# A change to a kernel

A Trainium2 kernel in raw Bass. Each change is traced through the code before it is run; then its result is given, and at the end why.

## The inputs

From the reference program:

~~~python
D_MODEL = 1024
BATCH = 1
SEQ = 512
DEPTH = 2
DEC_BATCH = 8
DEC_SEQ = 8
PAST_LEN = 4096
PAGE_SIZE = 128
N_MIXERS = 2
N_HEADS = 4
DK = D_MODEL // 8
DV = D_MODEL // 4
QK_W = N_HEADS * DK
V_W = N_HEADS * DV
CONV_W = 4
GATE_RANK = 16
GLA_NORMALIZER = 16.0
D_FF = ((8 * D_MODEL // 3 + 255) // 256) * 256
MLSTM_CHUNK = 64
GLA_CHUNK = 32
N_MLSTM = (DEPTH + 1) // 2
N_GLA = DEPTH // 2
EPS = 1e-6
kernel_name = 'hybrid_mlstm_gla_macaron_step'
_drawn_inputs = setup_inputs
def setup_inputs(seed: int = 0) -> dict:
    key = jax.random.key(seed)
    ks = jax.random.split(key, 24)
    nrm = lambda k, shape, s: jax.random.normal(k, shape, jnp.float32) * s
    mlstm_in_w = 2 * QK_W + 2 * V_W + 2 * N_HEADS
    gla_in_w = 2 * QK_W + 2 * V_W + GATE_RANK
    f_bias = jnp.linspace(3.0, 6.0, N_HEADS, dtype=jnp.float32)[None, :] + nrm(ks[15], (N_MLSTM, N_HEADS), 0.01)
    return {
        'x_prompt': nrm(ks[0], (BATCH, SEQ, D_MODEL), 1.0),
        'x_sample': nrm(ks[1], (DEC_BATCH, DEC_SEQ, D_MODEL), 1.0),
        'state_mlstm_C': nrm(ks[2], (N_MLSTM, DEC_BATCH, N_HEADS, DK, DV), 0.5),
        'state_mlstm_n': nrm(ks[3], (N_MLSTM, DEC_BATCH, N_HEADS, DK), 0.5),
        'state_mlstm_m': nrm(ks[4], (N_MLSTM, DEC_BATCH, N_HEADS), 0.5),
        'state_mlstm_conv': nrm(ks[5], (N_MLSTM, DEC_BATCH, CONV_W - 1, 2 * QK_W), 1.0),
        'state_gla_S': nrm(ks[6], (N_GLA, DEC_BATCH, N_HEADS, DK, DV), 0.5),
        'norm_w': 1.0 + nrm(ks[7], (DEPTH, 3, D_MODEL), 0.02),
        'final_norm_w': 1.0 + nrm(ks[8], (D_MODEL,), 0.02),
        'ffn_w_gate': nrm(ks[9], (DEPTH, 2, D_MODEL, D_FF), D_MODEL ** -0.5),
        'ffn_w_up': nrm(ks[10], (DEPTH, 2, D_MODEL, D_FF), D_MODEL ** -0.5),
        'ffn_w_down': nrm(ks[11], (DEPTH, 2, D_FF, D_MODEL), D_FF ** -0.5),
        'mlstm_w_in': nrm(ks[12], (N_MLSTM, D_MODEL, mlstm_in_w), D_MODEL ** -0.5),
        'mlstm_conv_w': nrm(ks[13], (N_MLSTM, CONV_W, 2 * QK_W), CONV_W ** -0.5),
        'mlstm_conv_b': nrm(ks[14], (N_MLSTM, 2 * QK_W), 0.01),
        'mlstm_b_i': nrm(ks[16], (N_MLSTM, N_HEADS), 0.1),
        'mlstm_b_f': f_bias,
        'mlstm_hnorm_w': 1.0 + nrm(ks[17], (N_MLSTM, V_W), 0.02),
        'mlstm_w_out': nrm(ks[18], (N_MLSTM, V_W, D_MODEL), V_W ** -0.5),
        'gla_w_in': nrm(ks[19], (N_GLA, D_MODEL, gla_in_w), D_MODEL ** -0.5),
        'gla_w_a2': nrm(ks[20], (N_GLA, GATE_RANK, QK_W), GATE_RANK ** -0.5),
        'gla_b_a': nrm(ks[21], (N_GLA, QK_W), 0.01),
        'gla_hnorm_w': 1.0 + nrm(ks[22], (N_GLA, V_W), 0.02),
        'gla_w_out': nrm(ks[23], (N_GLA, V_W, D_MODEL), V_W ** -0.5),
    }
def setup_inputs(seed=0):
    import zlib
    import numpy as np
    out = dict(_drawn_inputs(seed))
    spreads = {}
    factors = {'final_norm_w': 2.995, 'mlstm_hnorm_w': 3.27, 'gla_b_a': 8.0, 'gla_hnorm_w': 6.328}
    for name, (base, spread) in spreads.items():
        noise = np.random.default_rng([zlib.crc32(name.encode()), seed]).standard_normal(out[name].shape)
        drawn = base * np.exp(spread * noise) if base else spread * noise
        out[name] = __import__('jax').numpy.asarray(drawn.astype(out[name].dtype))
    for name, factor in factors.items():
        out[name] = (out[name] * factor).astype(out[name].dtype)
    return out
~~~

## The kernel

This version passes the check below. Parts that the changes do not touch are left out, as marked.

~~~python
import concourse.bass as bass
from concourse import mybir
from contextlib import ExitStack
import numpy as np
D_MODEL = 1024
SEQ, DEC_BATCH, DEC_SEQ = 512, 8, 8
N_HEADS, DK, DV = 4, 128, 256
CONV_W = 4
GATE_RANK = 16
GLA_NORMALIZER = 16.0
D_FF = 2816
EPS = 1e-6
P = 128
SAMPLE = DEC_BATCH * DEC_SEQ
TOK = SAMPLE + SEQ
HALF_TOK = TOK // 2
KT_X = D_MODEL // P
GROUPS = ((0, 8), (8, 8), (16, 6))
N_CH = SEQ // P
TT = 1 + N_CH
# ... lines 21 to 26 left out
QK_SCALE = DK ** -0.5
D_MAX = 1e12
N_NORMS = 7
SSQ_LAST = 4 * (N_NORMS - 1)
def schedule():
    out, pair, hidden, seven = [], 0, 0, 0
    for layer in range(2):
        for part in ("a", "mixer", "b"):
            norm = 3 * layer + ("a", "mixer", "b").index(part)
            if part == "mixer":
                for kind, pairs in (("QK", 4), ("MIX", 8), ("OUT", 4)):
                    out.append(dict(kind=kind, pairs=pairs, base=pair, mixer=layer, norm=norm, k=KT_X))
                    pair += pairs
                continue
# ... lines 41 to 48 stand in the diff
    return out, pair
PHASES, N_PAIRS = schedule()
def constants():
    s, t = np.arange(P)[:, None], np.arange(P)[None, :]
    ident = np.eye(P, dtype=np.float32)
    ones = np.ones((P, P), np.float32)
# ... lines 55 to 67 left out
C_ID, C_ONE, C_CAUSAL, C_CAUSAL_S = 0, P, 2 * P, 3 * P
# ... lines 69 to 73 left out
GATES = F_AT + N_HEADS
# ... lines 75 to 82 left out
UNIT = KT_X // 2 * P
# ... lines 84 to 87 left out
def program(nc, io):
# ... lines 89 to 91 left out
    with ctx:
        def sb(name, shape, dt=f32):
            return ctx.enter_context(nc.sbuf_tensor(name, shape, dt))
        def sem(name):
            return ctx.enter_context(nc.semaphore(name))
# ... lines 97 to 99 left out
        raw = sb("raw", [P, 4, KT_X * P])
        w_hi, w_lo = sb("w_hi", [P, 4, KT_X * P], f32r), sb("w_lo", [P, 4, KT_X * P], f32r)
# ... lines 102 to 106 left out
        th_hi = inner.enter_context(nc.sbuf_tensor("th_hi", [P, 4, 4, HALF_TOK], f32r))
# ... lines 108 to 110 left out
        rstd = sb("rstd", [P, TOK])
        rstd_tok = sb("rstd_tok", [P, TT])
        norm_w = sb("norm_w", [P, N_NORMS, KT_X])
# ... lines 114 to 136 left out
        conv_buf = inner.enter_context(nc.sbuf_tensor("conv_buf", [P, 4, CONV_ALL], f32))
        inner.close()
        th_lo = inner.enter_context(nc.sbuf_tensor("th_lo", [P, 4, 4, HALF_TOK], f32r))
# ... lines 140 to 147 left out
        ps = ctx.enter_context(nc.psum_tensor("ps", [P, 8, 512], f32))
        ident, ones = cst[:, C_ID:C_ID + P], cst[:, C_ONE:C_ONE + P]
# ... lines 150 to 155 left out
        def T(i):
            return scratch[:, i, :]
        def T2(i):
            return scratch[:, i:i + 2, :]
        def cut2(ap):
            return ap.rearrange("p (c n) -> p c n", c=2)
# ... lines 162 to 165 left out
        def bcast_mid(ap, n):
            return ap.unsqueeze(1).to_broadcast([ap.shape[0], n, ap.shape[1]])
# ... lines 168 to 187 left out
        def half_of(ap, c):
            return ap[..., c * HALF_TOK:(c + 1) * HALF_TOK]
        def late_weights(tensor, pp, blk, n):
            at = (2 * (pp - 2) + blk) * n
            return tensor[:, :, :].rearrange("p k n -> p (k n)")[:, at:at + n]
        def unit(buf, half, u):
# ... lines 194 to 206 stand in the diff
        norm_in, const_in, state_in, state_out, out_done = (sem(n) for n in (
            "norm_in", "const_in", "state_in", "state_out", "out_done"))
        hi_done, lo_done, pe_done, psum_free = (sem(n) for n in ("hi_done", "lo_done", "pe_done", "psum_free"))
        tg_ready, silu_done, h_ready, hh_done, hl_ready = (sem(n) for n in (
            "tg_ready", "silu_done", "h_ready", "hh_done", "hl_ready"))
# ... lines 212 to 217 stand in the diff
            sem(n) for n in ("pre_ready", "tap_done", "conv_ready", "tail_done", "silu_qk", "og_done",
                             "gate_hi_done", "gate_lo_done"))
        gates_done, gates_copied, rz_ready, rz_exp, rexp_ready, rexp_done, cols_done, cols_ready = (
            sem(n) for n in ("gates_done", "gates_copied", "rz_ready", "rz_exp", "rexp_ready", "rexp_done",
                             "cols_done", "cols_ready"))
        rows_out, bc_in, scores_done, ktok_done, e_ready, e_exp, qw_ready, ktok_ready, att_ready = (
            sem(n) for n in ("rows_out", "bc_in", "scores_done", "ktok_done", "e_ready", "e_exp", "qw_ready",
                             "ktok_ready", "att_ready"))
        u_done, states_ready, qn_ready, num_done, den_abs, den_ready, den_sq, ht_ready = (sem(n) for n in (
            "u_done", "states_ready", "qn_ready", "num_done", "den_abs", "den_ready", "den_sq", "ht_ready"))
        hsq_done, hsum_done, hvar_ready, hr_ready, y_ready, y_hi, y_lo, state_ready = (sem(n) for n in (
            "hsq_done", "hsum_done", "hvar_ready", "hr_ready", "y_ready", "y_hi", "y_lo", "state_ready"))
        lq_ready, lvl_done = ([sem(f"{n}{i}") for i in range(2)] for n in ("lq_ready", "lvl_done"))
        alow_ready, z_done, z_taken, dln_done, dsum_ready, dec_ready = (
            sem(n) for n in ("alow_ready", "z_done", "z_taken", "dln_done", "dsum_ready", "dec_ready"))
        mx_done, mx_free, rt_done, rt_taken = (sem(n) for n in ("mx_done", "mx_free", "rt_done", "rt_taken"))
        zero_done, keys_b_done, hsq_sum, vs_hi_done, vs_lo_done, pool_chain = (
            sem(n) for n in ("zero_done", "keys_b_done", "hsq_sum", "vs_hi_done", "vs_lo_done", "pool_chain"))
        att_zero, stage_done, stage_taken = sem("att_zero"), sem("stage_done"), sem("stage_taken")
        num_s_done, ht_s_ready, hsq_s_done, us_half, st_half = (sem(n) for n in (
            "num_s_done", "ht_s_ready", "hsq_s_done", "us_half", "st_half"))
        fsum_done = sem("fsum_done")
        final_ready, dve_chain, act_chain = sem("final_ready"), sem("dve_chain"), sem("act_chain")
# ... lines 241 to 244 left out
        def _(sp):
# ... lines 246 to 254 left out
            def load_mix(pair, mixer, first):
                for blk in range(2):
                    s = 2 * (pair % 2) + blk
                    sp.wait_ge(lo_done, 2 * pair + blk - 3)
                    sp.dma_start(raw[:, s, :], io["w_mix"][32 * mixer + first + blk, :, :]).then_inc(raw_full[s], 16)
            def load(ph, i, s, first=False):
                n = 2 * ph["base"] + 4 * i + s
                if not first:
                    sp.wait_ge(lo_done, n - 3)
                sp.dma_start(raw[:, s, 0:ph["k"] * P],
                             block_source(ph, i, s).rearrange("o p n -> p (o n)")).then_inc(raw_full[s], 16)
            def state_load(mixer, h):
                src, u = io["state_c"] if mixer == 0 else io["state_g"], N_HEADS * mixer + h
                if u:
                    sp.wait_ge(state_out, 32 * u)
                sp.dma_start(state_s[:, :, :], src[:, h, :, :].rearrange("b k v -> k b v")).then_inc(state_in, 16)
            def state_store(mixer, h):
                dst_s, dst_p = (io["c_s"], io["c_p"]) if mixer == 0 else (io["s_s"], io["s_p"])
                sp.wait_ge(state_ready, N_HEADS * mixer + h + 1)
                sp.dma_start(dst_s[:, h, :, :].rearrange("b k v -> k b v"), state_s[:, :, :]).then_inc(state_out, 16)
                sp.dma_start(dst_p[h, :, :], state[:, N_CH - 1, :]).then_inc(state_out, 16)
# ... lines 276 to 360 left out
            sp.wait_ge(state_out, 32 * 2 * N_HEADS)
            sp.wait_ge(out_done, 16 * (3 + 2 * KT_X))
        @block.tensor
        def _(pe):
# ... lines 365 to 385 left out
            def feature_pair(ph, i, half):
# ... lines 387 to 389 left out
                for blk in range(2):
                    slot = 2 * half + blk
                    pe.wait_ge(lo_done, 2 * pair + blk + 1)
# ... lines 393 to 402 left out
            def seven_pair(ph, i, half):
                m = 2 * i + half
                pair, w, b = ph["base"] + m, ph["seven"] + m, 4 * half
                even, odd = (lambda buf, k: buf[:, 2 * k, :]), (lambda buf, k: buf[:, 2 * k + 1, :])
                def product(u, bank, right, first):
                    for k in range(KT_X // 2):
                        ws = slice(k * P, (k + 1) * P)
                        wh, wl = unit(w_hi, half, u)[:, ws], unit(w_lo, half, u)[:, ws]
                        xh, xl = right(k)
                        for j, (left, b_) in enumerate(((wh, xh), (wh, xl), (wl, xh))):
                            ins = nc.tensor.matmul(ps[:, bank, FIRST], left, b_, start=first and k == 0 and j == 0,
                                                   stop=k == KT_X // 2 - 1 and j == 2, skip_group_check=True)
                    return ins
                def x_tiles(pick, c):
# ... lines 417 to 457 stand in the diff
                if consumer:
                    iteration(0, first_norm=True, bank_wait=ph["base"] > 0)
                    with pe.Fori(1, ph["pairs"] // 2) as i:
                        iteration(i)
                else:
                    with pe.Fori(0, ph["pairs"] // 2) as i:
                        iteration(i)
            def pairwise(bank, bank_s, left, right):
                for c in range(N_CH):
                    ts = slice(SAMPLE + c * P, SAMPLE + (c + 1) * P)
# ... lines 468 to 880 left out
            def last_down(ph):
# ... lines 882 to 900 left out
                early, last = range(ph["k"] - 1), range(ph["k"] - 1, ph["k"])
                pe.wait_ge(psum_free, base - 1)
                pe.wait_ge(hl_ready, ph["hidden"] - 1)
                piece(0, early)
                piece(1, early)
                pe.wait_ge(hl_ready, ph["hidden"])
                piece(0, last).then_inc(pe_done, 1)
                piece(1, last).then_inc(pe_done, 1)
                for j in range(2, 8):
                    pe.wait_ge(psum_free, base + j - 2)
                    piece(j, range(ph["k"])).then_inc(pe_done, 1)
# ... lines 912 to 927 left out
        def _(act):
            chain = [0]
            def own(ins):
                chain[0] += 1
                ins.then_inc(act_chain, 1)
                act.wait_ge(act_chain, chain[0])
            def split(ph, i, half, first=False):
                pair = ph["base"] + 2 * i + half
                if not first:
                    act.wait_ge(pe_done, pair - 1)
                for blk in range(2):
                    slot = 2 * half + blk
                    act.wait_ge(raw_full[slot], 8 * (pair - half) + 16)
                    nc.scalar.activation(w_hi[:, slot, :], raw[:, slot, :], ACT.Copy).then_inc(hi_done, 1)
            def split_next(j, i, half):
                ph = PHASES[j]
                if half == 0:
                    split(ph, i, 1, first=j == 0 and i is 0)
                elif isinstance(i, int) and 2 * i + 2 == ph["pairs"]:
                    if j + 1 < len(PHASES):
                        split(PHASES[j + 1], 0, 0)
                else:
                    split(ph, i + 1, 0)
            def unit_high(half, u, src):
                return nc.scalar.activation(by_tile(unit(w_hi, half, u)), src, ACT.Copy)
            def weights_high(ph, i, half):
# ... lines 954 to 996 stand in the diff
                nc.scalar.activation(h_hi[:, bass.ds(m, 1), :].rearrange("p o t -> p (o t)"), T(2), ACT.Copy)\
                    .then_inc(hh_done, 1)
            def t_high(ph, pp):
                n = 8 * ph["ffn"] + 2 * pp
                act.wait_ge(t_ready, n + 1)
                nc.scalar.activation(xn_hi[:, 2 * pp:2 * pp + 2, :], T2(3), ACT.Copy).then_inc(t_hi_done, 1)
# ... lines 1003 to 1008 left out
            def squares(norm, pp):
                if pp >= 2:
                    act.wait_ge(ssq_done, 4 * norm + pp - 1)
                nc.scalar.activation(T2(5) if pp == 0 else T2(3), x[:, 2 * pp:2 * pp + 2, :], ACT.Square)\
                    .then_inc(sq_done, 1)
# ... lines 1014 to 1049 stand in the diff
                        weights_high(PHASES[j + 1], 0, 0)
                        sums_high(PHASES[j + 1], 0, 0)
                    else:
                        split_next(j, pp // 2, pp % 2)
                    if ph["group"] == 0:
# ... lines 1055 to 1063 left out
            def gates_copy(mixer):
                act.wait_ge(gates_done, mixer + 1)
                n, dst = (GATES, T(8)) if mixer == 0 else (GATE_RANK, T(2))
                nc.scalar.activation(two(dst[0:n, :]), ps[0:n, 4:6, 0:HALF_TOK], ACT.Copy).then_inc(gates_copied, 1)
            def mlstm_conv(base):
                def first_tap(m):
# ... lines 1070 to 1075 left out
                    buf, w = conv_buf[:, m % 4, :], m // 2 + N_HEADS * (m % 2)
# ... lines 1077 to 1082 left out
                def silu(m):
                    act.wait_ge(conv_ready, m + 1)
                    dst, out = (kt if m % 2 else qt)[:, m // 2, :], conv_out_at(m)
                    nc.scalar.activation(samples(dst), conv_seq(out)[:, :, 0:DEC_SEQ], ACT.Silu)
                    nc.scalar.activation(dst[:, SAMPLE:TOK], out[:, CONV_P:CONV_OUT], ACT.Silu).then_inc(silu_qk, 1)
# ... lines 1088 to 1336 left out
        def _(pool):
            G = nc.gpsimd
            G.memset(vs_lo[SAMPLE:P, :].bitcast(f32), 0.0).then_inc(zero_done, 1)
            for u in range(2 * N_HEADS):
# ... lines 1341 to 1349 left out
                G.tensor_copy(k_hl[0:SAMPLE, :], k_tok_s[:, :]).then_inc(pool_chain, 1)
# ... lines 1351 to 1361 left out
                nc.gpsimd.tensor_tensor(T(5), T(5), T(6), ALU.add).then_inc(hsq_sum, 1)
        @block.vector
        def _(dve):
            V = nc.vector
            chain = [0]
            def own(ins):
                chain[0] += 1
                ins.then_inc(dve_chain, 1)
                dve.wait_ge(dve_chain, chain[0])
            def split(ph, i, half):
                pair = ph["base"] + 2 * i + half
                for blk in range(2):
                    slot = 2 * half + blk
                    dve.wait_ge(hi_done, 2 * pair + blk + 1)
                    V.tensor_tensor(w_lo[:, slot, :], raw[:, slot, :], w_hi[:, slot, :].bitcast(f32),
                                    ALU.subtract).then_inc(lo_done, 1)
            def split_next(j, i, half):
                ph = PHASES[j]
                if half == 0:
                    split(ph, i, 1)
                elif isinstance(i, int) and 2 * i + 2 == ph["pairs"]:
                    if j + 1 < len(PHASES):
                        split(PHASES[j + 1], 0, 0)
                else:
                    split(ph, i + 1, 0)
            def unit_low(half, u, src):
                return V.tensor_tensor(by_tile(unit(w_lo, half, u)), src, by_tile(unit(w_hi, half, u)).bitcast(f32),
                                       ALU.subtract)
            def sum_3(ph, i, half):
                pair = ph["base"] + 2 * i + half
                for blk in range(2):
# ... lines 1393 to 1426 stand in the diff
                dve.wait_ge(psum_free, ph["base"] + m + 1)
                dve.wait_ge(hh_done, ph["hidden"] + m + 1)
# ... lines 1429 to 1473 stand in the diff
                even, odd = T(3), T(4)
                if pp:
                    dve.wait_ge(t_lo_done, n)
                own(V.tensor_tensor(T2(3), xn_hi[:, xs, :].bitcast(f32), xn_lo[:, xs, :].bitcast(f32), ALU.add))
                V.tensor_tensor(T2(3), T2(3), bcast_mid(rstd[:, :], 2), ALU.mult).then_inc(t_ready, 1)
                dve.wait_ge(t_ready, n + 1)
                own(V.tensor_tensor(T(5)[:, FIRST], even[:, SECOND], even[:, FIRST], ALU.subtract))
                V.tensor_tensor(T(6)[:, FIRST], odd[:, SECOND], even[:, SECOND], ALU.subtract)
                own(V.tensor_tensor(T(5)[:, SECOND], odd[:, SECOND], T(5)[:, FIRST], ALU.subtract))
                V.tensor_tensor(T(6)[:, SECOND], odd[:, FIRST], T(5)[:, SECOND], ALU.subtract).then_inc(t_ready, 1)
                dve.wait_ge(t_hi_done, n + 1)
                V.tensor_tensor(xn_lo[:, xs, :], T2(3), xn_hi[:, xs, :].bitcast(f32), ALU.subtract)\
# ... lines 1486 to 1493 stand in the diff
                dve.wait_ge(xn_hi_done, KT_X * norm + m + 1)
                V.scalar_tensor_tensor(xn_lo[:, m, :], x[:, m, :], norm_w[:, norm, m:m + 1],
                                       xn_hi[:, m, :].bitcast(f32), ALU.mult, ALU.subtract).then_inc(xn_ready, 1)
            def add_squares(norm, pp):
                dve.wait_ge(sq_done, 4 * norm + pp + 1)
                if pp:
                    if pp > 1:
                        dve.wait_ge(ssq_done, 4 * norm + pp - 1)
                    V.tensor_tensor(T2(5), T2(5), T2(3), ALU.add).then_inc(ssq_done, 1)
                if pp == 3:
# ... lines 1504 to 1510 stand in the diff
                norm_variance()
                dve.wait_ge(rstd_ready, n + 1)
            def evac_g(ph, i, half):
                m = 2 * i + half
                q = ph["plain"] + m
                pair = ph["base"] + m
                b = 4 * half
                V.tensor_tensor(cut2(T(0)), ps[:, b:b + 2, 0:HALF_TOK], cut2(rstd[:, :]), ALU.mult)\
                    .then_inc(tg_ready, 1)
                V.tensor_tensor(cut2(T(1)), ps[:, b + 2:b + 4, 0:HALF_TOK], cut2(rstd[:, :]), ALU.mult)\
                    .then_inc(psum_free, 1)
                dve.wait_ge(psum_free, pair + 1)
                dve.wait_ge(silu_done, q + 1)
                V.tensor_tensor(T(2), T(0), T(1), ALU.mult).then_inc(h_ready, 1)
                dve.wait_ge(hh_done, ph["hidden"] + m + 1)
                hh = h_hi[:, bass.ds(m, 1), :].rearrange("p o t -> p (o t)").bitcast(f32)
                V.tensor_tensor(h_lo[:, bass.ds(m, 1), :].rearrange("p o t -> p (o t)"), T(2), hh, ALU.subtract)\
# ... lines 1528 to 1555 stand in the diff
                xs = x[:, 2 * pp:2 * pp + 2, :].rearrange("p m (c n) -> p (m c) n", c=2)
                ins = V.scalar_tensor_tensor(xs, ps[:, b:b + 4, 0:HALF_TOK], scale, xs, ALU.mult, ALU.add)
                ins.then_inc(psum_free, 1)
                if final:
                    dve.wait_ge(psum_free, ph["base"] + pp + 1)
# ... lines 1561 to 1572 stand in the diff
                        for n in ((0, 1), (2,), (3,), ())[pp]:
                            t_sums(ph, n)
                    add_to_x(ph, pp, 0.5, final=ph["last"])
                    if ph["last"]:
# ... lines 1577 to 1626 left out
            def before_conv(m):
                b, buf = 4 * (m // 2 % 2) + 2 * (m % 2), conv_buf[:, m % 4, :]
# ... lines 1629 to 1676 left out
            def gla_qk(j, ph):
                for pp in range(4):
# ... lines 1679 to 1686 left out
                    for blk in range(2):
                        b = 4 * (pp % 2) + 2 * blk
                        dst, scale = (kt[:, pp, :], 1.0) if blk else (qt[:, pp, :], QK_SCALE)
# ... lines 1690 to 1765 left out
            def mlstm_mix(j, ph):
                def split_at(idx):
                    split(ph, idx // 2, idx % 2)
                def take_columns():
                    dve.wait_ge(cols_done, 1)
                    src = ps[:, 7, 0:8 * TT].rearrange("p (t n) -> p t n", n=8)
# ... lines 1772 to 2089 left out
def kernel(**inputs):
# ... lines 2091 to 2141 left out
    for group in (arrays, small):
# ... lines 2143 to 2150 left out
    for name, shape in outs.items():
        io[name] = nc.dram_tensor("out_" + name, shape, mybir.dt.float32, kind="ExternalOutput").ap()
    io["rows"] = nc.dram_tensor("rows_all", (3, N_HEADS, TOK), mybir.dt.float32).ap()
# ... lines 2154 to 2163 left out
~~~

## The check

Each version is built for the chip and then run in the instruction-level simulator with its race detector on. The run must end, and the outputs must be finite and agree with the reference within bounds. A version can fail by a data race, a semaphore race, a deadlock, NaN or inf, wrong values, a read of memory that it has not written, or a refusal by the build. The simulator fills memory that was never written with NaN and refuses most reads of bytes that still belong to an earlier tile.

## Change 1, to the kernel above

~~~diff
--- before.py
+++ after.py
@@ -41,8 +41,9 @@
             ffn = 2 * layer + (part == "b")
             for g, (k0, k) in enumerate(GROUPS):
                 out.append(dict(kind="G", pairs=k, base=pair, ffn=ffn, norm=norm, k=KT_X, k0=k0,
-                                group=g, hidden=hidden, seven=seven, plain=hidden - seven))
-                pair, hidden, seven = pair + k, hidden + k, seven + (k if g else 0)
+                                group=g, hidden=hidden, seven=seven - (0 if g else 2), plain=2 * ffn,
+                                scaled=6 * ffn - 2))
+                pair, hidden, seven = pair + k, hidden + k, seven + (k if g else k - 2)
                 out.append(dict(kind="D", pairs=4, base=pair, ffn=ffn, norm=norm, k=k, k0=k0,
                                 group=g, hidden=hidden, last=g == len(GROUPS) - 1))
                 pair += 4
@@ -194,13 +195,20 @@
             return buf[:, 2 * half + u // 2, u % 2 * UNIT:(u % 2 + 1) * UNIT]
         def raw_tiles(half, blk, odd):
             return raw[:, 2 * half + blk, :].rearrange("p (k o n) -> p k o n", o=2, n=P)[:, :, odd, :]
+        def units_03(buf, half):
+            return buf[:, 2 * half:2 * half + 2, :].rearrange("p s n -> p (s n)")                .rearrange("p (u k n) -> p u k n", u=4, n=P)[:, 0:4:3, :, :]
+        def units_12(buf, half):
+            return buf[:, 2 * half:2 * half + 2, :].rearrange("p s n -> p (s n)")[:, UNIT:3 * UNIT]                .rearrange("p (u n) -> p u n", n=UNIT)
+        def gate_tiles(half):
+            return raw[:, 2 * half, :].rearrange("p (k o n) -> p o k n", o=2, n=P)
         def by_tile(ap):
             return ap.rearrange("p (k n) -> p k n", n=P)
         def step(i, half):
             return (i, 1) if half == 0 else (i + 1, 0)
-        S1, S2, S3, S4 = (T(t)[:, 0:UNIT] for t in (8, 9, 7, 6))
+        S1, S2, S3, S4 = (T(t)[:, 0:UNIT] for t in (9, 8, 7, 6))
+        S32 = T2(7)[:, :, 0:UNIT]
         FIRST, SECOND = slice(0, HALF_TOK), slice(HALF_TOK, TOK)
-        P1_COPY, U2_COPY, U4_COPY = T(3)[:, FIRST], T(3)[:, SECOND], T(4)[:, FIRST]
+        P7_COPY = T(3)[:, FIRST]
         PIECES = ((0, CUT), (CUT, TOK))
         raw_full = [sem(f"raw_full{s}") for s in range(4)]
         x_in = [sem(f"x_in{i}") for i in range(4)]
@@ -212,6 +220,8 @@
         sum_ready, unit_hi, unit_lo, product_done, copy_done, part_ready, gate_done = (sem(n) for n in (
             "sum_ready", "unit_hi", "unit_lo", "product_done", "copy_done", "part_ready", "gate_done"))
         t_ready, t_hi_done, t_lo_done = (sem(n) for n in ("t_ready", "t_hi_done", "t_lo_done"))
+        even_ready, u_sum, u_hi_done, u_lo_done, gate_ready, up_ready = (sem(n) for n in (
+            "even_ready", "u_sum", "u_hi_done", "u_lo_done", "gate_ready", "up_ready"))
         xn_hi_done, sq_done, xn_ready, ssq_done, var_ready, rstd_ready = (sem(n) for n in (
             "xn_hi_done", "sq_done", "xn_ready", "ssq_done", "var_ready", "rstd_ready"))
         pre_ready, tap_done, conv_ready, tail_done, silu_qk, og_done, gate_hi_done, gate_lo_done = (
@@ -417,41 +427,42 @@
                     return lambda k: (half_of(pick(xn_hi, k), c), half_of(pick(xn_lo, k), c))
                 def t_tiles(t):
                     return lambda k: (th_hi[:, t, k, :], th_lo[:, t, k, :])
-                pe.wait_ge(t_lo_done, 8 * (ph["ffn"] + 1))
-                pe.wait_ge(unit_lo, 5 * w + 1)
+                if ph["group"]:
+                    pe.wait_ge(t_lo_done, 8 * (ph["ffn"] + 1))
+                else:
+                    pe.wait_ge(u_lo_done, 4 * (ph["ffn"] + 1))
+                pe.wait_ge(lo_done, 2 * pair + 1)
                 product(0, b + 1, x_tiles(even, 0), True).then_inc(product_done, 1)
-                pe.wait_ge(lo_done, 2 * pair + 1)
-                product(1, b, x_tiles(odd, 0), True).then_inc(product_done, 1)
-                pe.wait_ge(unit_lo, 5 * w + 2)
-                pe.wait_ge(copy_done, 3 * w + 1)
+                pe.wait_ge(unit_lo, 3 * w + 1)
+                product(1, b + 3, t_tiles(2), True).then_inc(product_done, 1)
+                pe.wait_ge(copy_done, 4 * w + 1)
                 product(2, b + 1, t_tiles(1), False).then_inc(product_done, 1)
-                pe.wait_ge(unit_lo, 5 * w + 3)
-                product(3, b + 2, t_tiles(2), True).then_inc(product_done, 1)
-                pe.wait_ge(unit_lo, 5 * w + 4)
-                pe.wait_ge(copy_done, 3 * w + 2)
+                product(3, b, x_tiles(odd, 0), False).then_inc(product_done, 1)
+                pe.wait_ge(unit_lo, 3 * w + 2)
+                pe.wait_ge(copy_done, 4 * w + 3)
                 product(0, b + 1, t_tiles(0), False).then_inc(product_done, 1)
                 pe.wait_ge(lo_done, 2 * pair + 2)
-                product(1, b + 3, t_tiles(3), True).then_inc(product_done, 1)
-                pe.wait_ge(unit_lo, 5 * w + 5)
-                pe.wait_ge(copy_done, 3 * w + 3)
+                product(1, b + 2, t_tiles(3), False).then_inc(product_done, 1)
+                pe.wait_ge(unit_lo, 3 * w + 3)
+                pe.wait_ge(copy_done, 4 * w + 4)
                 return product(2, b + 1, x_tiles(odd, 1), False)
             def token_sums(norm):
                 pe.wait_ge(ssq_done, 4 * (norm + 1))
                 if norm == 0:
                     pe.wait_ge(const_in, CONST_ALL)
                 for j in range(3):
-                    ins = nc.tensor.matmul(ps[:, j, HALF_TOK:HALF_TOK + 192], ones, T(5)[:, 192 * j:192 * (j + 1)],
+                    ins = nc.tensor.matmul(ps[:, 2 * j + 1, HALF_TOK:HALF_TOK + 192], ones, T(5)[:, 192 * j:192 * (j + 1)],
                                            start=True, stop=True)
                 return ins
             def phase(ph):
                 consumer = ph["kind"] == "G" and ph["group"] == 0
-                seven = ph["kind"] == "G" and ph["group"] > 0
+                seven = ph["kind"] == "G"
                 def iteration(i, first_norm=False, bank_wait=True):
                     for half in range(2):
                         pair = ph["base"] + 2 * i + half
                         if bank_wait:
                             pe.wait_ge(psum_free, pair - 1)
-                        ins = (seven_pair if seven else feature_pair)(ph, i, half)
+                        ins = (seven_pair if seven and not first_norm else feature_pair)(ph, i, half)
                         if first_norm and half == 0:
                             ins = token_sums(ph["norm"])
                         ins.then_inc(pe_done, 1)
@@ -954,43 +965,47 @@
                 pair = ph["base"] + 2 * i + half
                 act.wait_ge(pe_done, pair - 1)
                 act.wait_ge(raw_full[2 * half], 8 * (pair - half) + 16)
-                unit_high(half, 0, raw_tiles(half, 0, 0)).then_inc(unit_hi, 1)
-                unit_high(half, 1, raw_tiles(half, 0, 1)).then_inc(hi_done, 1)
+                nc.scalar.activation(units_03(w_hi, half), gate_tiles(half), ACT.Copy).then_inc(hi_done, 1)
             def sums_high(ph, i, half):
-                w = ph["seven"] + 2 * i + half
-                act.wait_ge(sum_ready, 4 * w + 3)
-                unit_high(half, 2, by_tile(S2)).then_inc(unit_hi, 1)
-                unit_high(half, 3, by_tile(S3)).then_inc(unit_hi, 1)
-            def product_copy(dst, half):
-                return nc.scalar.activation(dst, ps[:, 4 * half + 1, FIRST], ACT.Copy).then_inc(copy_done, 1)
+                act.wait_ge(sum_ready, 4 * (ph["seven"] + 2 * i + half) + 3)
+                nc.scalar.activation(units_12(w_hi, half), S32, ACT.Copy).then_inc(unit_hi, 1)
+            def product_copy(dst, half, bank):
+                return nc.scalar.activation(dst, ps[:, 4 * half + bank, FIRST], ACT.Copy).then_inc(copy_done, 1)
             def seven_start(ph, i, half):
-                w = ph["seven"] + 2 * i + half
-                act.wait_ge(product_done, 6 * w + 1)
-                product_copy(P1_COPY, half)
-                unit_high(half, 0, by_tile(S1)).then_inc(unit_hi, 1)
+                act.wait_ge(product_done, 6 * (ph["seven"] + 2 * i + half) + 1)
+                product_copy(ps[:, 4 * half, FIRST], half, 1)
+                if ph["group"] == 0:
+                    unit_high(half, 0, by_tile(S1)).then_inc(unit_hi, 1)
             def seven_rest(j, ph, i, half, last):
                 pair, w = ph["base"] + 2 * i + half, ph["seven"] + 2 * i + half
+                if ph["group"]:
+                    unit_high(half, 0, by_tile(S1)).then_inc(unit_hi, 1)
                 act.wait_ge(product_done, 6 * w + 2)
+                product_copy(P7_COPY, half, 3)
                 act.wait_ge(raw_full[2 * half + 1], 8 * (pair - half) + 16)
                 unit_high(half, 1, raw_tiles(half, 1, 1)).then_inc(hi_done, 1)
                 act.wait_ge(product_done, 6 * w + 3)
-                product_copy(U2_COPY, half)
+                product_copy(ps[:, 4 * half + 2, FIRST], half, 1)
                 unit_high(half, 2, by_tile(S4)).then_inc(unit_hi, 1)
                 if not last:
                     weights_high(ph, *step(i, half))
                 act.wait_ge(product_done, 6 * w + 5)
-                product_copy(U4_COPY, half)
+                act.wait_ge(copy_done, 4 * w + 2)
+                product_copy(ps[:, 4 * half + 3, FIRST], half, 1)
                 if last:
                     split(PHASES[j + 1], 0, 0)
                 else:
                     sums_high(ph, *step(i, half))
             def seven_rows(ph, i, half, last):
                 m = 2 * i + half
-                w, pair, q = ph["seven"] + m, ph["base"] + m, ph["hidden"] + m
-                act.wait_ge(part_ready, 4 * w + 1)
-                nc.scalar.activation(T(0)[:, FIRST], T(0)[:, FIRST], ACT.Silu)
-                act.wait_ge(pe_done, pair + 1)
-                nc.scalar.activation(T(0)[:, SECOND], ps[:, 4 * half + 1, FIRST], ACT.Silu).then_inc(gate_done, 1)
+                w, pair = ph["seven"] + m, ph["base"] + m
+                if ph["group"]:
+                    act.wait_ge(pe_done, pair + 1)
+                    src = ps[:, 4 * half:4 * half + 2, FIRST]
+                else:
+                    act.wait_ge(gate_ready, ph["scaled"] + m + 1)
+                    src = cut2(T(0))
+                nc.scalar.activation(cut2(T(0)), src, ACT.Silu).then_inc(gate_done, 1)
                 if not last:
                     seven_start(ph, *step(i, half))
                 act.wait_ge(psum_free, pair + 1)
@@ -1014,36 +1029,51 @@
             def norm_root(n):
                 act.wait_ge(var_ready, n + 1)
                 nc.scalar.activation(rstd[:, :], T(7), ACT.Sqrt).then_inc(rstd_ready, 1)
-            def evac_g(ph, i, half):
+            def evac_g(ph, i, half, between=None):
                 m = 2 * i + half
                 q = ph["plain"] + m
                 act.wait_ge(tg_ready, q + 1)
                 nc.scalar.activation(T(0), T(0), ACT.Silu).then_inc(silu_done, 1)
+                if between:
+                    between()
                 act.wait_ge(h_ready, q + 1)
                 nc.scalar.activation(h_hi[:, bass.ds(m, 1), :].rearrange("p o t -> p (o t)"), T(2), ACT.Copy)\
                     .then_inc(hh_done, 1)
+            def u_even(ph, pp):
+                act.wait_ge(ssq_done, 4 * ph["norm"] + 3)
+                if pp >= 2:
+                    act.wait_ge(u_sum, 4 * ph["ffn"] + pp - 1)
+                nc.scalar.activation(T(3 + pp % 2), x[:, 2 * pp, :], ACT.Copy,
+                                     scale=norm_w[:, ph["norm"], 2 * pp:2 * pp + 1]).then_inc(even_ready, 1)
+            def u_high(ph, pp):
+                act.wait_ge(u_sum, 4 * ph["ffn"] + pp + 1)
+                nc.scalar.activation(th_hi[:, :, pp, :], T2(0).rearrange("p a (c n) -> p (a c) n", c=2), ACT.Copy)\
+                    .then_inc(u_hi_done, 1)
             def g_phase(j, ph):
                 n = ph["pairs"] // 2
-                def iteration(i):
-                    for half in range(2):
-                        split_next(j, i, half)
-                        if ph["group"] == 0 and half == 0 and i is 0:
-                            norm_root(ph["norm"])
-                        evac_g(ph, i, half)
                 def seven_iteration(i, last=False):
                     for half in range(2):
                         seven_rest(j, ph, i, half, last and half == 1)
                         seven_rows(ph, i, half, last and half == 1)
                 if ph["group"]:
+                    first = 0
                     seven_start(ph, 0, 0)
-                    with act.Fori(0, n - 1) as i:
-                        seven_iteration(i)
-                    seven_iteration(n - 1, last=True)
-                    return
-                iteration(0)
-                with act.Fori(1, n - 1) as i:
-                    iteration(i)
-                iteration(n - 1)
+                else:
+                    first = 1
+                    split_next(j, 0, 0)
+                    u_even(ph, 0)
+                    for pp in range(4):
+                        if pp < 3:
+                            u_even(ph, pp + 1)
+                        u_high(ph, pp)
+                    norm_root(ph["norm"])
+                    evac_g(ph, 0, 0)
+                    weights_high(ph, 1, 0)
+                    sums_high(ph, 1, 0)
+                    evac_g(ph, 0, 1, lambda: seven_start(ph, 1, 0))
+                with act.Fori(first, n - 1) as i:
+                    seven_iteration(i)
+                seven_iteration(n - 1, last=True)
             def d_phase(j, ph):
                 for pp in range(4):
                     if pp == 3 and not ph["last"]:
@@ -1393,34 +1423,38 @@
                     dve.wait_ge(raw_full[2 * half + blk], 8 * (pair - half) + 16)
                 V.tensor_tensor(by_tile(S3), raw_tiles(half, 0, 0), raw_tiles(half, 1, 0), ALU.subtract)\
                     .then_inc(sum_ready, 1)
-            def sum_1(ph, i, half):
-                w = ph["seven"] + 2 * i + half
+            def sum_1(half):
                 V.tensor_tensor(by_tile(S1), raw_tiles(half, 1, 0), raw_tiles(half, 1, 1), ALU.add)\
                     .then_inc(sum_ready, 1)
-                dve.wait_ge(unit_hi, 5 * w + 1)
-                unit_low(half, 0, raw_tiles(half, 0, 0)).then_inc(unit_lo, 1)
             def sum_2(ph, i, half):
                 dve.wait_ge(sum_ready, 4 * (ph["seven"] + 2 * i + half) + 2)
                 V.tensor_tensor(by_tile(S2), by_tile(S1), raw_tiles(half, 0, 0), ALU.subtract).then_inc(sum_ready, 1)
             def sum_4(ph, i, half):
+                dve.wait_ge(sum_ready, 4 * (ph["seven"] + 2 * i + half) + 3)
+                V.tensor_tensor(by_tile(S4), raw_tiles(half, 0, 1), by_tile(S2), ALU.subtract).then_inc(sum_ready, 1)
+            def weights_low(ph, i, half):
                 m = 2 * i + half
-                dve.wait_ge(sum_ready, 4 * (ph["seven"] + m) + 3)
-                V.tensor_tensor(by_tile(S4), raw_tiles(half, 0, 1), by_tile(S2), ALU.subtract).then_inc(sum_ready, 1)
                 dve.wait_ge(hi_done, 2 * (ph["base"] + m) + 1)
-                unit_low(half, 1, raw_tiles(half, 0, 1)).then_inc(lo_done, 1)
-            def sums_low(ph, i, half):
-                w = ph["seven"] + 2 * i + half
-                dve.wait_ge(unit_hi, 5 * w + 2)
-                unit_low(half, 2, by_tile(S2)).then_inc(unit_lo, 1)
-                dve.wait_ge(unit_hi, 5 * w + 3)
-                unit_low(half, 3, by_tile(S3)).then_inc(unit_lo, 1)
-            def part(dst, half, bank, copy):
-                return V.tensor_tensor(dst, ps[:, 4 * half + bank, FIRST], copy, ALU.add).then_inc(part_ready, 1)
+                V.tensor_tensor(units_03(w_lo, half), gate_tiles(half), units_03(w_hi, half).bitcast(f32),
+                                ALU.subtract).then_inc(lo_done, 1)
+                dve.wait_ge(unit_hi, 3 * (ph["seven"] + m) + 1)
+                V.tensor_tensor(units_12(w_lo, half), S32, units_12(w_hi, half).bitcast(f32), ALU.subtract)\
+                    .then_inc(unit_lo, 1)
+            def rows_scale(ph, i, half):
+                m = 2 * i + half
+                dve.wait_ge(pe_done, ph["base"] + m + 1)
+                V.tensor_tensor(cut2(T(0)), ps[:, 4 * half:4 * half + 2, FIRST], cut2(rstd[:, :]), ALU.mult)\
+                    .then_inc(gate_ready, 1)
+                dve.wait_ge(part_ready, ph["seven"] + m + 1)
+                V.tensor_tensor(T(1), T(1), rstd[:, :], ALU.mult).then_inc(up_ready, 1)
             def rows_product(ph, i, half):
                 m = 2 * i + half
                 w = ph["seven"] + m
                 dve.wait_ge(gate_done, w + 1)
-                dve.wait_ge(part_ready, 4 * w + 4)
+                if ph["group"]:
+                    dve.wait_ge(part_ready, w + 1)
+                else:
+                    dve.wait_ge(up_ready, ph["scaled"] + m + 1)
                 V.tensor_tensor(T(2), T(0), T(1), ALU.mult).then_inc(psum_free, 1)
             def rows_low(ph, i, half):
                 m = 2 * i + half
@@ -1429,45 +1463,69 @@
                 hh = h_hi[:, bass.ds(m, 1), :].rearrange("p o t -> p (o t)").bitcast(f32)
                 V.tensor_tensor(h_lo[:, bass.ds(m, 1), :].rearrange("p o t -> p (o t)"), T(2), hh, ALU.subtract)\
                     .then_inc(hl_ready, 1)
+            def sums_early(ph, i, half):
+                sum_3(ph, i, half)
+                sum_1(half)
+                sum_2(ph, i, half)
+                sum_4(ph, i, half)
+                weights_low(ph, i, half)
             def seven_pair(j, ph, i, half, before, last):
                 pair, w = ph["base"] + 2 * i + half, ph["seven"] + 2 * i + half
                 after = step(i, half)
+                if before and ph["group"]:
+                    rows_product(ph, *before)
+                elif before:
+                    rows_scale(ph, *before)
                 if not last:
-                    dve.wait_ge(unit_lo, 5 * w + 3)
+                    dve.wait_ge(unit_lo, 3 * w + 1)
                     sum_3(ph, *after)
-                if before:
+                if before and ph["group"]:
+                    rows_low(ph, *before)
+                elif before:
                     rows_product(ph, *before)
                 dve.wait_ge(sum_ready, 4 * w + 4)
-                dve.wait_ge(unit_hi, 5 * w + 4)
+                dve.wait_ge(unit_hi, 3 * w + 2)
                 unit_low(half, 0, by_tile(S1)).then_inc(unit_lo, 1)
-                if before:
-                    rows_low(ph, *before)
                 dve.wait_ge(hi_done, 2 * pair + 2)
                 unit_low(half, 1, raw_tiles(half, 1, 1)).then_inc(lo_done, 1)
-                dve.wait_ge(copy_done, 3 * w + 1)
-                dve.wait_ge(product_done, 6 * w + 2)
-                part(T(0)[:, FIRST], half, 0, P1_COPY)
-                dve.wait_ge(unit_hi, 5 * w + 5)
+                if before and ph["group"] == 0:
+                    rows_low(ph, *before)
+                if not last:
+                    dve.wait_ge(unit_lo, 3 * w + 2)
+                    sum_1(after[1])
+                dve.wait_ge(unit_hi, 3 * w + 3)
                 unit_low(half, 2, by_tile(S4)).then_inc(unit_lo, 1)
                 if last:
                     split(PHASES[j + 1], 0, 0)
                 else:
-                    dve.wait_ge(unit_lo, 5 * w + 4)
-                    sum_1(ph, *after)
                     sum_2(ph, *after)
-                dve.wait_ge(copy_done, 3 * w + 2)
-                dve.wait_ge(product_done, 6 * w + 4)
-                part(T(4)[:, SECOND], half, 2, U2_COPY)
-                if not last:
-                    dve.wait_ge(unit_lo, 5 * w + 5)
+                    dve.wait_ge(unit_lo, 3 * w + 3)
                     sum_4(ph, *after)
-                dve.wait_ge(copy_done, 3 * w + 3)
-                part(T(1)[:, SECOND], half, 2, U4_COPY)
-                if not last:
-                    sums_low(ph, *after)
+                    weights_low(ph, *after)
+                dve.wait_ge(copy_done, 4 * w + 4)
                 dve.wait_ge(product_done, 6 * w + 6)
-                dve.wait_ge(part_ready, 4 * w + 2)
-                part(T(1)[:, FIRST], half, 3, T(4)[:, SECOND])
+                V.tensor_tensor(cut2(T(1)), ps[:, 4 * half + 2:4 * half + 4, FIRST], bcast_mid(P7_COPY, 2), ALU.add)\
+                    .then_inc(part_ready, 1)
+            def u_sums(ph, pp):
+                n = 4 * ph["ffn"] + pp
+                even, odd, w_odd = T(3 + pp % 2), x[:, 2 * pp + 1, :], norm_w[:, ph["norm"], 2 * pp + 1:2 * pp + 2]
+                dve.wait_ge(even_ready, n + 1)
+                if pp:
+                    dve.wait_ge(u_lo_done, n)
+                own(V.tensor_tensor(T(0)[:, FIRST], even[:, SECOND], even[:, FIRST], ALU.subtract))
+                V.scalar_tensor_tensor(T(1)[:, FIRST], odd[:, SECOND], w_odd, even[:, SECOND], ALU.mult, ALU.subtract)
+                own(V.scalar_tensor_tensor(T(0)[:, SECOND], odd[:, SECOND], w_odd, T(0)[:, FIRST], ALU.mult,
+                                           ALU.subtract))
+                V.scalar_tensor_tensor(T(1)[:, SECOND], odd[:, FIRST], w_odd, T(0)[:, SECOND], ALU.mult,
+                                       ALU.subtract).then_inc(u_sum, 1)
+            def u_low(ph, pp):
+                n = 4 * ph["ffn"] + pp
+                dve.wait_ge(u_sum, n + 1)
+                dve.wait_ge(u_hi_done, n + 1)
+                if pp == 0 and ph["ffn"] % 2:
+                    dve.wait_ge(state_out, 32 * N_HEADS * (ph["ffn"] // 2 + 1))
+                V.tensor_tensor(th_lo[:, :, pp, :], T2(0).rearrange("p a (c n) -> p (a c) n", c=2),
+                                th_hi[:, :, pp, :].bitcast(f32), ALU.subtract).then_inc(u_lo_done, 1)
             def t_sums(ph, pp):
                 n = 8 * ph["ffn"] + 2 * pp
                 xs = slice(2 * pp, 2 * pp + 2)
@@ -1486,8 +1544,6 @@
                     .then_inc(t_lo_done, 1)
                 dve.wait_ge(t_ready, n + 2)
                 dve.wait_ge(t_hi_done, n + 2)
-                if pp == 0 and ph["ffn"] % 2:
-                    dve.wait_ge(state_out, 32 * N_HEADS * (ph["ffn"] // 2 + 1))
                 V.tensor_tensor(th_lo[:, :, pp, :], T2(5).rearrange("p a (c n) -> p (a c) n", c=2),
                                 th_hi[:, :, pp, :].bitcast(f32), ALU.subtract).then_inc(t_lo_done, 1)
             def xn_low(norm, m):
@@ -1504,7 +1560,7 @@
                     dve.wait_ge(ssq_done, 4 * norm + 3)
                     V.tensor_tensor(T(5), T(5), T(6), ALU.add).then_inc(ssq_done, 1)
             def norm_variance():
-                own(V.tensor_scalar(T(7).rearrange("p (j n) -> p j n", j=3), ps[:, 0:3, HALF_TOK:HALF_TOK + 192],
+                own(V.tensor_scalar(T(7).rearrange("p (j n) -> p j n", j=3), ps[:, 1:6:2, HALF_TOK:HALF_TOK + 192],
                                     1.0 / D_MODEL, EPS, ALU.mult, ALU.add))
                 V.reciprocal(T(7), T(7)).then_inc(var_ready, 1)
             def norm_rstd(n):
@@ -1528,28 +1584,33 @@
                     .then_inc(hl_ready, 1)
             def g_phase(j, ph):
                 n = ph["pairs"] // 2
-                def iteration(i):
-                    for half in range(2):
-                        split_next(j, i, half)
-                        dve.wait_ge(pe_done, ph["base"] + 2 * i + half + 1)
-                        if ph["group"] == 0 and half == 0 and i is 0:
-                            norm_rstd(ph["norm"])
-                        evac_g(ph, i, half)
                 if ph["group"]:
                     seven_pair(j, ph, 0, 0, None, False)
                     seven_pair(j, ph, 0, 1, (0, 0), False)
-                    with dve.Fori(1, n - 1) as i:
-                        seven_pair(j, ph, i, 0, (i - 1, 1), False)
-                        seven_pair(j, ph, i, 1, (i, 0), False)
-                    seven_pair(j, ph, n - 1, 0, (n - 2, 1), False)
-                    seven_pair(j, ph, n - 1, 1, (n - 1, 0), True)
-                    rows_product(ph, n - 1, 1)
-                    rows_low(ph, n - 1, 1)
-                    return
-                iteration(0)
-                with dve.Fori(1, n - 1) as i:
-                    iteration(i)
-                iteration(n - 1)
+                    first = 1
+                else:
+                    split_next(j, 0, 0)
+                    for pp in range(4):
+                        u_sums(ph, pp)
+                        u_low(ph, pp)
+                    dve.wait_ge(pe_done, ph["base"] + 1)
+                    norm_rstd(ph["norm"])
+                    evac_g(ph, 0, 0)
+                    sums_early(ph, 1, 0)
+                    dve.wait_ge(pe_done, ph["base"] + 2)
+                    evac_g(ph, 0, 1)
+                    seven_pair(j, ph, 1, 0, None, False)
+                    seven_pair(j, ph, 1, 1, (1, 0), False)
+                    first = 2
+                with dve.Fori(first, n - 1) as i:
+                    seven_pair(j, ph, i, 0, (i - 1, 1), False)
+                    seven_pair(j, ph, i, 1, (i, 0), False)
+                seven_pair(j, ph, n - 1, 0, (n - 2, 1), False)
+                seven_pair(j, ph, n - 1, 1, (n - 1, 0), True)
+                if ph["group"] == 0:
+                    rows_scale(ph, n - 1, 1)
+                rows_product(ph, n - 1, 1)
+                rows_low(ph, n - 1, 1)
             def add_to_x(ph, pp, scale, final):
                 dve.wait_ge(pe_done, ph["base"] + pp + 1)
                 b = 4 * (pp % 2)
@@ -1561,12 +1622,7 @@
             def d_phase(j, ph):
                 for pp in range(4):
                     if pp == 3 and not ph["last"]:
-                        after = PHASES[j + 1], 0, 0
-                        sum_3(*after)
-                        sum_1(*after)
-                        sum_2(*after)
-                        sum_4(*after)
-                        sums_low(*after)
+                        sums_early(PHASES[j + 1], 0, 0)
                     else:
                         split_next(j, pp // 2, pp % 2)
                     if ph["group"] == 0:
~~~

### Trace

1. Hunks in order.
 - `schedule`: `seven`, `plain`, `scaled` offsets.
 - Views: `units_03`, `units_12`, `gate_tiles`, `S1`/`S2` swapped, `S32`, `P7_COPY`.
 - Six new semaphores.
 - PE `seven_pair`: new product order and banks, with accumulation onto ACT-written banks. `token_sums` moves from banks 0, 1, 2 to 1, 3, 5. `phase` uses the seven-product form in group 0 after its first iteration.
 - ACT: merged copies, PSUM-to-PSUM `product_copy`, `u_even`, `u_high`, new `g_phase`.
 - DVE: `weights_low`, `rows_scale`, `sums_early`, reordered `seven_pair`, `u_sums`, `u_low`; `norm_variance` reads `ps[:, 1:6:2, ...]`; new `g_phase` and `d_phase` calls.

2. Do the counters stay aligned? For ffn 0, group 0 has `seven` = -2, so m = 2 gives w = 0 and m = 7 gives w = 5. Group 1 starts at 6 and group 2 at 14, ending at 20. For ffn 1, `seven` = 18, so m = 2 gives w = 20. `scaled` = -2 then 4, so `gate_ready` waits run 1..6, then 7..12. `plain` = 0, 2, matching two plain pairs per ffn. Aligned.

3. Increments per w: `sum_ready` 4, `unit_hi` 3 (`units_12`, S1, S4), `unit_lo` 3, `copy_done` 4, `product_done` 6 plus the `pe_done` increment, `part_ready` 1. DVE's final `product_done, 6 * w + 6` precedes the seventh product, which writes b+1, while DVE reads b+2 and b+3. These banks are disjoint.

4. Is the algebra complete? P1 goes to b+1 and is copied to b. Unit 1 (S3) times t2 goes to b+3 and is copied to `P7_COPY`. S2 times t1 accumulates on b+1 and is copied to b+2. Gate-odd times odd(0) accumulates on b. S1 times t0 accumulates on b+1 and is copied to b+3. Up-odd times t3 accumulates on b+2, and S4 times odd(1) on b+1. Adding `P7_COPY` to b+2 and b+3 gives both halves of T(1). `units_03` puts raw tile parity 0 in unit 0 and parity 1 in unit 3; `S32` gives T(7)=S3 to unit 1 and T(8)=S2 to unit 2. Consistent.

5. Are the written-bits set where a matmul without start follows an ACT write? The Trainium skill's PSUM page says ScalarE writes leave those bits alone and the matmul adds only where they are set. Banks b and b+2 are 0, 2, 4, 6. The preceding plain pair or D pair wrote their columns 0:288 by matmul. `token_sums` clears bits only in banks 1, 3, 5, and banks 1 and 5 restart at `product(0, b + 1, ..., True)`, bank 3 at `product(1, b + 3, ..., True)`. That explains the move to odd banks, and closes this.

6. Reuse of scratch. S3 and S2 are rewritten after `unit_lo 3w+1`, S1 after `3w+2`, S4 after `3w+3`; each such count follows the DVE low read and, through `unit_hi`, the ACT read. `P7_COPY` for w is written after ACT's `seven_rows` of w-1 waited for `psum_free`, which `rows_product` raises only behind `part_ready` (directly or through `up_ready`). T(0) and T(1) are protected by the same chain.

7. Raw and weight slots. `load` waits `lo_done` n-3; for the gate slot of pair+2 that is 2·pair+1, raised by `weights_low` after `sum_1` and `sum_4` on the same queue. S1 overwrites w unit 0 only after `product_done 6w+1`; up-odd overwrites unit 1 after 6w+2; S4 overwrites unit 2 after 6w+3.

8. New T tiles. `u_even` waits `ssq_done` 4·norm+3, past all reads of T(3), T(4) by the square sums; T(3+pp%2) is reused after `u_sum`. `u_high` writes `th_hi[:, :, pp, :]` and `u_low` writes `th_lo` before `u_lo_done`; PE waits for 4·(ffn+1). The moved `state_out` wait sits in the first `u_low`, ahead of the first `th_lo` write of odd ffn. Later `t_sums` follows DVE's `rows_scale` of m = 7, which waited for that pair's `pe_done`. Closed.

9. Deadlock in the prologue? ACT `weights_high(ph,1,0)` needs `pe_done` base+1; DVE `sums_early` then meets `sums_high`; `seven_start(1,0)` needs PE's first product, which needs `psum_free` base+1 from `evac_g(0,0)` and the finished `weights_low`. Every link has an earlier producer.

10. Is `token_sums` writing bank 5 ordered after bank 5's earlier reader? The previous D pair is half 1, banks 4 to 7. `ssq_done` 4·(norm+1) needs squares of x[:, 6:8], which `add_to_x` pp = 3 produced after reading those banks. Ordered after that D pair's read.

11. Is the read of bank 5 ordered before the next PE write there? In iteration 0, half 0, `ins = token_sums(ph["norm"])` and then `pe_done` rises to base+1. PE goes on to half 1, whose output lies in banks 4 to 7: `evac_g` reads `ps[:, b:b + 2]` and `ps[:, b + 2:b + 4]` with b = 4. Its bank wait is `psum_free, pair - 1` = base, met by the previous phase, and skipped when base is 0. Its printed weight waits are `lo_done` 2·pair+1 and 2·pair+2, raised by DVE's `split_next(j, 0, 0)`, which stands before `norm_rstd`.

12. DVE meanwhile does `split_next`, four `u_sums`/`u_low`, waits `pe_done` base+1, then `norm_variance` reads `ps[:, 1:6:2, 288:480]`, that is banks 1, 3, 5. No printed wait makes PE's half 1 writes to bank 5 columns 0:288 follow this read, and DVE does not wait for `pe_done` base+2 before it. The bytes differ, yet the PSUM page says a TensorE write and a VectorE read of one bank and quadrant collide even at disjoint columns. Formerly banks 0, 1, 2 were read while half 1 used 4 to 7. Lines 393-402, the rest of `feature_pair`, are left out; a wait on `var_ready` or `rstd_ready` there would close it.

13. How wide is the window? Between `split_next` and the read, DVE runs sixteen sums and four subtractions, so half 1's matmuls can be in flight when the read starts. It occurs in norm 0 already, in the first phase.

14. Weighing: counters, algebra, bits and reuse close. The open access found here is the variance read of bank 5 against half 1 of the plain pair, met first in phase 0. The forecast is a PSUM bank conflict, with doubt as to whether disjoint columns are reported.

Verdict before the run: it fails with a data race (chance of passing: 42 in 100).

### Result

The version failed with a data race.

~~~text
PsumBankConflict: PSUM bank conflict (core 0): DVE READ(ps) and the earlier PE WRITE(ps) both use PSUM bank 5, partitions 0-31, and nothing orders them: the earlier instruction is PE instruction #147 and engine DVE is only synchronized with PE instructions through #99.
Prior Instruction I-1633 :  PE Matmult out=[dt.float32@ps_set+2560:[[4096, 128], [1, 288]]] in=[dt.float32r@xn_hi_set+4320:[[4608, 128], [1, 288]], dt.float32r@w_lo_set+2944:[[4096, 128], [1, 128]]] start_tensor_calc=False stop_tensor_calc=True tile_size=(128, 128) tile_position=(0, 0) 
Current Instruction I-15643 : DVE TensorScalarPtr wait:S[pe_done]>=1 out=[dt.float32@scratch_set+4032:[[5760, 128], [1, 576]]] in=[dt.float32@ps_set+800:[[4096, 128], [1024, 3], [1, 192]], 0.0009765625, 0.000001] op0=AluOpType.mult reverse0=False op1=AluOpType.add reverse1=False apply_transpose=False is_tensor_scalar_addr=False is_scalar_tensor_tensor=False is_tensor_tensor_scan=False negate_second_output=False  update:S[dve_chain]++1
  F
~~~

## Trying a fix

Steps 12 and 14 found this fault. PE `#147` writes `ps_set+2560`, bank 5, columns 0:288; the DVE read at `ps_set+800` takes banks 1, 3, 5, ordered only through `#99`. Half 1 needs a `var_ready` wait. Left-out mixer calls likely share the slip, so the old banks return as default.

~~~diff
--- before.py
+++ after.py
@@ -447,10 +447,10 @@
                 pe.wait_ge(copy_done, 4 * w + 4)
                 return product(2, b + 1, x_tiles(odd, 1), False)
-            def token_sums(norm):
+            def token_sums(norm, banks=(0, 1, 2)):
                 pe.wait_ge(ssq_done, 4 * (norm + 1))
                 if norm == 0:
                     pe.wait_ge(const_in, CONST_ALL)
                 for j in range(3):
-                    ins = nc.tensor.matmul(ps[:, 2 * j + 1, HALF_TOK:HALF_TOK + 192], ones, T(5)[:, 192 * j:192 * (j + 1)],
+                    ins = nc.tensor.matmul(ps[:, banks[j], HALF_TOK:HALF_TOK + 192], ones, T(5)[:, 192 * j:192 * (j + 1)],
                                            start=True, stop=True)
                 return ins
@@ -463,7 +463,9 @@
                         if bank_wait:
                             pe.wait_ge(psum_free, pair - 1)
+                        if first_norm and half == 1:
+                            pe.wait_ge(var_ready, ph["norm"] + 1)
                         ins = (seven_pair if seven and not first_norm else feature_pair)(ph, i, half)
                         if first_norm and half == 0:
-                            ins = token_sums(ph["norm"])
+                            ins = token_sums(ph["norm"], (1, 3, 5))
                         ins.then_inc(pe_done, 1)
                 if consumer:
@@ -1560,10 +1562,10 @@
                     dve.wait_ge(ssq_done, 4 * norm + 3)
                     V.tensor_tensor(T(5), T(5), T(6), ALU.add).then_inc(ssq_done, 1)
-            def norm_variance():
-                own(V.tensor_scalar(T(7).rearrange("p (j n) -> p j n", j=3), ps[:, 1:6:2, HALF_TOK:HALF_TOK + 192],
+            def norm_variance(banks=slice(0, 3)):
+                own(V.tensor_scalar(T(7).rearrange("p (j n) -> p j n", j=3), ps[:, banks, HALF_TOK:HALF_TOK + 192],
                                     1.0 / D_MODEL, EPS, ALU.mult, ALU.add))
                 V.reciprocal(T(7), T(7)).then_inc(var_ready, 1)
-            def norm_rstd(n):
-                norm_variance()
+            def norm_rstd(n, banks=slice(0, 3)):
+                norm_variance(banks)
                 dve.wait_ge(rstd_ready, n + 1)
             def evac_g(ph, i, half):
@@ -1595,5 +1597,5 @@
                         u_low(ph, pp)
                     dve.wait_ge(pe_done, ph["base"] + 1)
-                    norm_rstd(ph["norm"])
+                    norm_rstd(ph["norm"], slice(1, 6, 2))
                     evac_g(ph, 0, 0)
                     sums_early(ph, 1, 0)
~~~

`var_ready` rises after the variance read, through `own` and the reciprocal, so half 1 of the plain pair writes bank 5 later. The read needs only `pe_done` at base + 1, raised before the new wait, so no cycle forms. Left-out callers get banks 0, 1, 2 on both engines, as in the passing version. The remaining risk is a second fault in the reordered products or in counts behind left-out lines. Chance of passing: 77 in 100.

The patched version passed the check.

The run confirms that the edits together pass the check; the patched version was not run on a chip. The `var_ready` wait cures the fault. It holds all of half 1 of iteration 0, not only the writes to bank 5, until the variance read and the reciprocal are done. The banks 0, 1, 2 default takes back the odd banks for left-out callers; it rests on a guess at those lines, and no run tested it alone, so it is not proven.

## Why change 1 failed

The rule comes from the Trainium skill's PSUM page: a TensorE write and a VectorE read in one bank and quadrant at the same time raise PSUM_COLLISION even at disjoint columns, and the colliding reader mostly gets wrong data. A run on the chip can go wrong when the two overlap in time (not run). Before the change no wait was needed, because the read used banks 0 to 2, disjoint from half 1's.

The trace in hindsight. Steps 11 and 12 decided it, and they hold.

Step 12 left open the omitted rest of `feature_pair`; the message settles that no wait there holds the write back. Step 14's doubt whether disjoint columns are reported is settled: they are. Step 13's first phase fits the wait `S[pe_done]>=1`.

Step 10 describes the predecessor rightly for norm 3 alone among the G phases: norm 0 has none, and by `schedule` OUT precedes norms 2 and 5, and its evacuation is left out. Step 5's reason for the odd banks still applies in the patched version, which keeps banks 1, 3 and 5 for group 0. The run of the patched version named no second fault.

To carry over. When a change moves a matmul's output to other PSUM banks, compare the reader's banks and quadrants, not its columns, with all that the PE may write after the increment the reader waits for and before any wait that orders it after the read. Before moving them back instead of adding a wait, check which written-bits its `start=True` clears for later accumulation.
